# A change to a kernel

A Trainium2 kernel in raw Bass. Each change is traced through the code before it is run; then its result is given, and at the end why.

## The inputs

From the reference program:

~~~python
D_MODEL = 1024
BATCH = 1
SEQ = 512
DEPTH = 2
DEC_BATCH = 8
DEC_SEQ = 4
PAST_LEN = 4096
PAGE_SIZE = 128
D_MIX = 2 * D_MODEL
D_CONV = D_MIX // 2
D_SSD = D_MIX - D_CONV
SSD_HEAD_DIM = 64
SSD_HEADS = D_SSD // SSD_HEAD_DIM
SSD_GROUPS = 2
SSD_HEADS_PER_GROUP = SSD_HEADS // SSD_GROUPS
SSD_STATE = 128
SSD_CONV = 4
SSD_CHUNK = 128
SHORT_CONV = 3
D_XBC = D_SSD + 2 * SSD_GROUPS * SSD_STATE
D_IN_PROJ = 3 * D_CONV + D_SSD + D_XBC + SSD_HEADS
D_FF = 2816
N_EXPERTS = 8
TOP_K = 2
D_FF_EXPERT = D_FF // TOP_K
N_DENSE = (DEPTH + 1) // 2
N_MOE = DEPTH // 2
EPS = 1e-6
kernel_name = 'hymba_style_shortconv_ssd_hybrid_step'
~~~

The reference program's inputs, by name, type and shape:

~~~text
x_prompt: float32 [1, 512, 1024]
x_sample: float32 [8, 4, 1024]
c_prompt: float32 [1, 1024]
c_sample: float32 [8, 1024]
state_conva: float32 [2, 8, 2, 1024]
state_convb: float32 [2, 8, 3, 1536]
state_ssm: float32 [2, 8, 16, 64, 128]
ada_w: float32 [2, 1024, 6144]
ada_b: float32 [2, 6144]
norm_pre_mix: float32 [2, 1024]
norm_post_mix: float32 [2, 1024]
norm_pre_ffn: float32 [2, 1024]
norm_post_ffn: float32 [2, 1024]
w_in: float32 [2, 1024, 5648]
w_out: float32 [2, 2048, 1024]
conva_w: float32 [2, 3, 1024]
convb_w: float32 [2, 4, 1536]
convb_b: float32 [2, 1536]
dt_bias: float32 [2, 16]
a_log: float32 [2, 16]
d_skip: float32 [2, 16]
ssd_norm: float32 [2, 1024]
ffd_w_gate: float32 [1, 1024, 2816]
ffd_w_up: float32 [1, 1024, 2816]
ffd_w_down: float32 [1, 2816, 1024]
moe_router: float32 [1, 1024, 8]
moe_w_gate: float32 [1, 8, 1024, 1408]
moe_w_up: float32 [1, 8, 1024, 1408]
moe_w_down: float32 [1, 8, 1408, 1024]
~~~

## The kernel

This version passes the check below. Parts that the changes do not touch are left out, as marked.

~~~python
from contextlib import ExitStack
import numpy as np
import concourse.bass as bass
from concourse import mybir
ALU = mybir.AluOpType
ACT = mybir.ActivationFunctionType
F32 = mybir.dt.float32
F32R = mybir.dt.float32r
AX_X = mybir.AxisListType.X
P = 128
D = 1024
KT = D // P
SEQ = 512
NB, TS = 8, 4
NS = NB * TS
T = SEQ + NS
HALF = T // 2
DEPTH = 2
HEADS, HD, NST = 16, 64, 128
GROUPS = 2
GH = HEADS // GROUPS
GT = KT // GROUPS
CH = 128
NCH = SEQ // CH
XBC = 12
FT = 11
NE = 8
NEXP = (2, NE)
CAP = 256
CAPT = CAP // P
MAXU = (2 * T + NE * (CAP - 1)) // CAP
SLAB = KT * P
# ... lines 33 to 43 stand in the diff
        out[name] = (at, at + n)
        at += n
    return out, at
PACK, NPACK = columns(("ada_b", MODS), ("pre_mix", KT), ("post_mix", KT), ("pre_ffn", KT), ("post_ffn", KT),
# ... lines 48 to 51 left out
N_XBC, N_MIX, N_GU, N_DOWN = XBC, 4 * KT, 2 * FT, KT
EP = (N_GU + N_DOWN) // 2
LAYER_PAIRS = (N_XBC + N_MIX + 2 * KT) // 2 + NEXP[0] * EP
class Tally:
    def __init__(self, sem, engine):
        self.sem, self.engine, self.base, self.n = sem, engine, 0, 0
    def step(self, ins):
        ins.then_inc(self.sem, 1)
        self.n += 1
    def settle(self):
        self.engine.wait_ge(self.sem, self.base + self.n)
    def enter(self, i, each):
        outer = (self.base, self.n, each)
        self.base, self.n = self.base + self.n + i * each, 0
        return outer
    def leave(self, outer, times):
        base, n, each = outer
        assert self.n == each, (self.n, each)
        self.base, self.n = base, n + times * each
def hybrid_decoder(nc, xT, cT, pack, const, count, w_router, s_conva, s_convb, s_ssm, w_ada, w_xbc, w_mix, w_out, w_gu0, w_dn0, w_gu1,
# ... lines 72 to 74 left out
    with ExitStack() as ctx:
        def sb(name, shape, dt=F32, where=ctx):
            return where.enter_context(nc.sbuf_tensor(name, shape, dt))
        def sem(name):
            return ctx.enter_context(nc.semaphore(name))
        raw = sb("raw", [P, 2, SLABMAX])
# ... lines 81 to 92 stand in the diff
        coef = sb("coef", [P, KT, NM])
        comb = sb("comb", [P, 5, NE])
        usb = sb("usb", [P, XBC, NB, 3 + TS])
        h_hi = sb("h_hi", [P, KT, T], F32R)
# ... lines 97 to 102 stand in the diff
            mix = sb("mix", [P, XBC + KT, T], F32, mixer)
            usa = sb("usa", [P, KT, NB, 2 + TS], F32, mixer)
        with ExitStack() as narrow:
            nar_hi = sb("nar_hi", [P, KT * HEADS], F32R, narrow)
# ... lines 107 to 111 left out
        with ExitStack() as routed:
            htok_hi = sb("htok_hi", [P, NCH + 1, D], F32R, routed)
            htok_lo = sb("htok_lo", [P, NCH + 1, D], F32R, routed)
            G = sb("G", [P, NCH + 1, CAP], F32R, routed)
# ... lines 116 to 118 left out
            place = sb("place", [P, NCH + 1, NE], F32, routed)
# ... lines 120 to 131 left out
        ps = ctx.enter_context(nc.psum_tensor("ps", [P, 8, 512], F32))
# ... lines 133 to 135 left out
        def prm(layer, name):
            a, b = PACK[name]
            return par[:, layer, a:b]
        def view(buf, at, *shape):
            v = buf[:, at:at + int(np.prod(shape))]
            if len(shape) == 2:
                v = v.rearrange("p (a b) -> p a b", a=shape[0])
            if len(shape) == 3:
                v = v.rearrange("p (a b c) -> p a b c", a=shape[0], b=shape[1])
            return v
# ... lines 146 to 149 left out
        def over(v, n):
            return v.unsqueeze(len(v.shape)).broadcast_to([*v.shape, n])
        ident, tri, ones = con("ident"), con("tri"), con("ones").to_broadcast([P, P])
        x = view(xreg, 0, KT, T)
# ... lines 154 to 159 stand in the diff
        xdt = view(xreg, 3072, GH * HD)
        xe = view(xreg, 3584, GH * HD)
        Bt = view(xreg, 4096, NST)
        cbm = view(xreg, 4224, CH)
# ... lines 164 to 183 left out
        cum = view(wreg, 5923, 5, HEADS)
# ... lines 185 to 189 left out
        nbp = view(wreg, 6419, XBC, 3)
# ... lines 191 to 216 left out
        PRIME = 2
# ... lines 218 to 220 left out
        hi_split = sem("hi_split")
# ... lines 222 to 228 stand in the diff
        sq_ready, stat_done, rstd_ready = sem("sq_ready"), sem("stat_done"), sem("rstd_ready")
# ... lines 230 to 232 left out
        narhi_ready, nar_ready, nar_done, nar_taken = (sem("narhi_ready"), sem("nar_ready"), sem("nar_done"),
                                                       sem("nar_taken"))
        dt_done, dt_x, dt_e, dA_ready = sem("dt_done"), sem("dt_x"), sem("dt_e"), sem("dA_ready")
        conv_done, xbc_ready = sem("conv_done"), sem("xbc_ready")
# ... lines 237 to 243 left out
        seq_in = [sem("seq_in0"), sem("seq_in1")]
# ... lines 245 to 251 stand in the diff
        y_out, staged, units_free = sem("y_out"), sem("staged"), sem("units_free")
# ... lines 253 to 261 left out
        FIRST, USES = [], []
        pair = 0
        for L in range(DEPTH):
# ... lines 265 to 269 left out
        def narrow_of(L, nth):
            return {(0, 0): (prm(0, "w_dt"), 1), (1, 0): (prm(1, "w_dt"), 2), (1, 1): (router[:, :], 3)}.get((L, nth))
# ... lines 272 to 279 stand in the diff
        block = ctx.enter_context(nc.Block())
# ... lines 281 to 285 left out
        def _(sp):
            sp.dma_start(cond[:, :, :].rearrange("p k b -> p (k b)"), cT).then_inc(params_in, 16)
# ... lines 288 to 290 left out
            sp.dma_start(xreg[:, :], xT).then_inc(x_in, 16)
# ... lines 292 to 295 left out
            for L in range(DEPTH):
# ... lines 297 to 311 left out
                else:
                    sp.wait_ge(table_ready, 1)
                    n = sp.value_load(units[0:1, 0:1], min_val=1, max_val=MAXU)
                    with sp.Fori(0, n) as u:
                        e = sp.value_load(units[0:1, bass.ds(u + 1, 1)], min_val=0, max_val=NE - 1)
                        m0 = u * EP + first["exp"]
                        def load_for_unit(m, odd, i, src, cols, back=2):
                            for s in range(2):
                                to, landed, _ = unit_raw(u, odd, i, s)
                                sp.wait_ge(lo_split, m * 2 + (s + 1 + PRIME - 2 * back))
                                sp.dma_start(to[:, 0:cols], src(s)).then_inc(landed, 16)
# ... lines 323 to 330 left out
            sp.dma_start(yT, xreg[:, :]).then_inc(y_out, 16)
# ... lines 332 to 359 stand in the diff
                    pool.wait_ge(chunk_pe, i + (KT * L + 1))
                    for j in range(GT):
                        nc.gpsimd.tensor_copy(x_st[j], mix[:, (i % 2) * GT + j, bass.ds((i // 2) * CH, CH)])
                    nc.gpsimd.tensor_copy(B_st, mix[:, i % 2 + B0, bass.ds((i // 2) * CH, CH)])
                    nc.gpsimd.tensor_copy(dA_st, dA[:, i // 2, bass.ds((i % 2) * GH, GH)]).then_inc(staged, 1)
# ... lines 365 to 367 left out
                    for g in range(GROUPS):
                        pool.wait_ge(seq_new, i * 2 + (g + 1 + 2 * NB * L))
                        pool.dma_start(o_ss[L, i, g], S0[:, g, :]).then_inc(seq_out[g], 16)
# ... lines 371 to 402 stand in the diff
            def hi(m, s, cols, where=None):
                src, landed, value = where or (raw[:, s, :], raw_landed[s], m * 16 + 16)
                act.wait_ge(landed, value)
                act.wait_ge(slabs_used, m * 2 + (s + 1))
                nc.scalar.copy(whi[:, s, 0:cols], src[:, 0:cols]).then_inc(hi_split, 1)
            def used(m, s):
                act.wait_ge(slabs_used, m * 2 + (s + 1 + PRIME))
# ... lines 410 to 412 left out
            def make_rstd(idx, n, to):
# ... lines 414 to 418 left out
                nc.scalar.activation(to, to, ACT.Exp, scale=-0.5).then_inc(rstd_ready, 1)
            def modulate(L, nth, shift):
                act.wait_ge(smp_ready, 2 * L + nth + 1)
                nc.scalar.copy(h_hi[:, :, SEQ:T], smp).then_inc(hhi_ready, 1)
                if narrow_of(L, nth):
                    w, _ = narrow_of(L, nth)
# ... lines 425 to 443 left out
            for L in range(DEPTH):
# ... lines 445 to 458 left out
                with act.Fori(0, N_XBC // 2) as i:
                    for s in range(2):
                        t = i * 2 + s
                        used(i + first["xbc"], s)
                        act.wait_ge(conv_done, t + (1 + (XBC + KT) * L))
                        nc.scalar.copy(halves(ub[:, 3:3 + T]), bank(s)).then_inc(taken[s], 1)
                        hi(i + (first["xbc"] + 1), s, SLAB)
                        act.wait_ge(conv_done, t + (2 + (XBC + KT) * L))
                        nc.scalar.activation(mix[:, t, :], acc, ACT.Silu).then_inc(xbc_ready, 1)
# ... lines 468 to 476 left out
                with act.Fori(0, KT) as i:
                    mA, mB = i * 2 + first["mix"], i * 2 + (first["mix"] + 1)
                    used(mA, 0)
                    nc.scalar.copy(halves(gc_s), bank(0)).then_inc(taken[0], 1)
# ... lines 481 to 487 left out
                    act.wait_ge(taken[0], mB + 2)
# ... lines 489 to 491 left out
                    nc.scalar.copy(halves(mix[:, i + XBC, :]), bank(1)).then_inc(taken[1], 1)
                    hi(mB + 1, 1, SLAB)
                act.wait_ge(taken[1], first["outA"] + 1)
                load_silu()
                with act.Fori(0, KT) as k:
                    nc.scalar.activation(mix[:, k + XBC, :], mix[:, k + XBC, :], ACT.Silu).then_inc(gz_ready, 1)
# ... lines 498 to 512 stand in the diff
                    make_rstd(NORMS * L + GATE + g, D // GROUPS, rg[g])
                with act.Fori(0, KT // 4) as i:
                    for s in range(2):
                        for odd in range(2):
                            gated_upper(i * 2 + s, odd)
# ... lines 518 to 524 stand in the diff
                        used(i + first["outB"], s)
                        if ahead:
                            hi(i + (first["outB"] + 1), s, SLAB)
                        act.wait_ge(taken[s], i + (first["outB"] + 2))
# ... lines 529 to 541 left out
                def gate_up(m0, j, cols, ta, tb, gate, hid, where=lambda s: None):
# ... lines 543 to 545 left out
                    nc.scalar.activation(ta, gate, ACT.Silu).then_inc(taken[0], 1)
                    if cols == SLAB:
                        hi(m + 1, 1, cols, where(1))
                    act.wait_ge(taken[1], m + 2)
# ... lines 550 to 629 left out
        def _(dve):
            st = Tally(dve_steps, dve)
            v = nc.vector
            def lo(m, s, cols, where=None):
                dve.wait_ge(hi_split, m * 2 + (s + 1))
                src = where[0] if where else raw[:, s, :]
                v.tensor_tensor(wlo[:, s, 0:cols], src[:, 0:cols], whi[:, s, 0:cols].bitcast(F32), ALU.subtract
                                ).then_inc(lo_split, 1)
# ... lines 638 to 697 left out
            def convolve(weights, taps, i, windows, tails, bias, before):
                n = weights.shape[-1] // taps
                o = 4 - taps
                st.step(v.tensor_copy(windows[:, i, :, taps - 1:taps - 1 + TS], seqs(ub[:, 3 + SEQ:3 + T])))
                st.step(v.tensor_copy(tails[:, i, :], ub[:, 3 + SEQ - (taps - 1):3 + SEQ]))
                before()
                st.settle()
                for j in range(taps):
                    w = weights[:, bass.ds(i + j * n, 1)]
                    a_p, a_s = ub[:, o + j:o + j + SEQ], windows[:, i, :, j:j + TS]
                    if j == 0:
                        st.step(v.tensor_scalar(acc[:, 0:SEQ], a_p, w, bias, ALU.mult, ALU.add))
                        st.step(v.tensor_scalar(seqs(acc[:, SEQ:T]), a_s, w, bias, ALU.mult, ALU.add))
                    else:
                        st.settle()
                        st.step(v.scalar_tensor_tensor(acc[:, 0:SEQ], a_p, w, acc[:, 0:SEQ], ALU.mult, ALU.add))
                        last = v.scalar_tensor_tensor(seqs(acc[:, SEQ:T]), a_s, w, seqs(acc[:, SEQ:T]), ALU.mult,
                                                      ALU.add)
                        if j < taps - 1:
                            st.step(last)
                last.then_inc(conv_done, 1)
            dve.sem_inc(lo_split, PRIME)
            dve.sem_inc(taken[0], 1)
            dve.sem_inc(taken[1], 1)
            dve.sem_inc(conv_done, 1)
            dve.sem_inc(xbc_ready, 1)
            dve.sem_inc(hid_ready, 1)
# ... lines 725 to 756 stand in the diff
                link(v.memset(sp_x, 0.0))
                dve.wait_ge(dt_done, L + 1)
                bias = prm(L, "dt_bias").unsqueeze(1).broadcast_to([P, NCH, HEADS])
# ... lines 760 to 773 left out
                link(v.scalar_tensor_tensor(dA, dt_t, -1.0, expA.unsqueeze(1).broadcast_to([P, 5, HEADS]), ALU.mult,
# ... lines 775 to 790 stand in the diff
                dve.wait_ge(cum_done, L + 1)
                st.step(v.tensor_copy(cum[:, 0:NCH, :], ps[:, 7, 0:64].rearrange("p (c h) -> p c h", c=NCH)))
                link(v.tensor_copy(cum[0:NS, NCH, :], ps[0:NS, 7, 128:144]))
                st.step(v.tensor_tensor(wend[:, 0:NCH, :], ps[:, 7, 64:128].rearrange("p (c h) -> p c h", c=NCH),
                                        cum[:, 0:NCH, :], ALU.subtract))
                v.tensor_tensor(wend[0:NS, NCH, :], ps[0:NS, 7, 144:160], cum[0:NS, NCH, :], ALU.subtract
# ... lines 797 to 803 stand in the diff
                                        con("tri_seq")[0:NS].unsqueeze(1).broadcast_to([NS, GROUPS, NS]), ALU.mult))
                xT_s = ps[0:NS, 4:6, :].rearrange("p a (h d) -> p (a h) d", d=HD)
                st.step(v.tensor_tensor(xdt_s[0:NS].rearrange("p (h d) -> p h d", h=HEADS), xT_s,
                                        over(dt_t[0:NS, NCH, :], HD), ALU.mult))
# ... lines 808 to 820 left out
                with dve.Fori(0, KT) as i:
                    outer = st.enter(i, 7 + 7 + 2 + 2 + 3)
# ... lines 823 to 848 left out
                    dve.wait_ge(conv_done, i + (XBC + 2 + (XBC + KT) * L))
                    v.tensor_tensor(halves(ya_f), bank(0), halves(acc), ALU.mult).then_inc(taken[0], 1)
# ... lines 851 to 864 left out
                    for j in range(GT):
                        y = mix[:, (i % 2) * GT + j, bass.ds(c * CH, CH)]
                        ins = v.scalar_tensor_tensor(y, y, prm(L, "d_skip")[:, bass.ds((i % 2) * GT + j, 1)],
# ... lines 868 to 870 left out
                    ins.then_inc(units_free, 1)
# ... lines 872 to 880 left out
                with dve.Fori(0, KT) as k:
                    dve.wait_ge(gz_ready, k + (KT * L + 1))
                    v.tensor_tensor(mix[:, k, :], mix[:, k, :], mix[:, k + XBC, :], ALU.mult).then_inc(gy_ready, 1)
# ... lines 884 to 890 stand in the diff
                    if k < KT:
# ... lines 892 to 902 left out
                for s in range(2):
                    dve.wait_ge(taken[s], first["outB"] + 1)
                def second_half(i, ahead):
                    for s in range(2):
                        used(i + first["outB"], s)
                        m_k = halves(x[:, i * 2 + s, :])
                        v.tensor_tensor(m_k, m_k, bank(s), ALU.add).then_inc(taken[s], 1)
                        if ahead:
                            lo(i + (first["outB"] + 1), s, SLAB)
                with dve.Fori(0, KT // 2 - 1) as i:
# ... lines 913 to 922 stand in the diff
                    link(v.memset(pr, 0.0))
# ... lines 924 to 927 left out
                    v.tensor_tensor(pr, pr, over(pm, NE), ALU.subtract).then_inc(router_x, 1)
# ... lines 929 to 982 left out
                def gate_up(m0, tiles, j, cols, ta, tb, up, hi_of, lo_of, where=lambda s: None):
                    m = m0 + j
                    lo(m + 1, 0, cols, where(0))
                    dve.wait_ge(taken[0], m + 2)
                    used(m, 1)
                    dve.wait_ge(hid_ready, tiles + j + 1)
                    v.tensor_tensor(tb, up, ta, ALU.mult).then_inc(taken[1], 1)
# ... lines 990 to 994 left out
                    if cols != SLAB:
# ... lines 996 to 1002 stand in the diff
                        gate_up(m0, tiles, FT - 1, SLABMAX, halves(ta), halves(tb), bank(1), hid_hi, hid_lo)
                        def down(j, cols):
                            for s in range(2):
                                dve.wait_ge(hid_ready, tiles + (FT + 1))
                                used(m0 + FT + j, s)
# ... lines 1008 to 1020 stand in the diff
                    def make_places(u):
                        for src, to in ((comb, own_comb), (place, own_place)):
                            ut.step(v.tensor_tensor(own8[:, :, :], src[:, :, :],
                                                    is_expert[:, bass.ds(u, 1), :].broadcast_to([P, NCH + 1, NE]),
# ... lines 1025 to 1031 left out
                        v.tensor_tensor(G[:, :, :], iota.unsqueeze(1).broadcast_to([P, NCH + 1, CAP]),
                                        over(own_place[:, :], CAP), ALU.is_equal).then_inc(G_ready, 1)
                    def ye_rest(u, k, s):
                        dve.wait_ge(yehi_ready, u * KT + (k + 1))
                        for c in range(CAPT):
                            ins = v.scalar_tensor_tensor(ye_lo[:, s, c * P:(c + 1) * P], ps[:, 2 * s + 1, c * P:(c + 1) * P],
                                                         cj[:, c:c + 1], ye_hi[:, s, c * P:(c + 1) * P].bitcast(F32),
                                                         ALU.mult, ALU.subtract)
                        ins.then_inc(ye_ready, 1)
                    def add(u, k, s):
                        dve.wait_ge(scattered, u * KT + (k + 1))
                        dve.wait_ge(f_cleared, 1)
                        dve.wait_ge(f_added, u * KT + PRIME)
                        f_k = halves(f_routed[:, k, :])
                        v.tensor_tensor(f_k, f_k, ps[:, 4 + 2 * s:6 + 2 * s, 0:HALF], ALU.add).then_inc(f_added, 1)
                    dve.sem_inc(f_added, PRIME)
# ... lines 1048 to 1050 left out
                    with dve.Fori(0, n) as u:
# ... lines 1052 to 1079 left out
                        for j in range(N_DOWN // 2):
                            down(j, j == 0, j < N_DOWN // 2 - 1)
                        ye_rest(u, KT - 1, 1)
                        for s in range(2):
                            add(u, KT - 2 + s, s)
# ... lines 1085 to 1091 stand in the diff
            def slab(m, s, kt, a_hi, a_lo, tile=None):
                pe.wait_ge(lo_split, m * 2 + (s + 1 + PRIME))
                pe.wait_ge(taken[s], m + 1)
                n = 0
                for k in range(kt):
                    if tile:
                        pe.wait_ge(tile[0], tile[1] + k + 1)
                    for w, a in ((whi, a_hi), (whi, a_lo), (wlo, a_hi)):
                        for half in range(2):
                            ins = mm(ps[:, 2 * s + half, 0:HALF], w[:, s, k * P:(k + 1) * P],
# ... lines 1102 to 1117 stand in the diff
                    pe.wait_ge(sq_ready, 5 * KT * L + base + n + 1)
                    for half in range(2):
                        ins = mm(to[:, half, :], ones, src(k)[:, half * HALF:(half + 1) * HALF], start=(n == 0),
                                 stop=(n == len(ks) - 1))
                ins.then_inc(stat_done, 1)
            def by_token(L, nth, to):
# ... lines 1124 to 1126 left out
                for k in range(KT):
                    pe.wait_ge(h_ready, (2 * L + nth) * KT + k + 1)
                    for m, (w, a) in enumerate(((nar_hi, h_hi), (nar_hi, h_lo), (nar_lo, h_hi))):
                        for half in range(2):
                            ins = mm(ps[0:n, 4 + half, 0:HALF], w[:, n * k:n * (k + 1)],
                                     a[:, k, half * HALF:(half + 1) * HALF], start=(k + m == 0),
                                     stop=(k == KT - 1 and m == 2))
                ins.then_inc(nar_done, 1)
                pe.wait_ge(nar_taken, count)
                for c in range(NCH + 1):
                    rows = CH if c < NCH else NS
                    ins = mm(to[0:rows, n * c:n * (c + 1)], nar_t[0:n, c * CH:c * CH + rows], ident[0:n, 0:n],
# ... lines 1139 to 1162 stand in the diff
                mm(ps[:, 7, 64:128], ones, dA_p, start=True, stop=True)
                mm(ps[0:NS, 7, 128:144], con("tri_seq")[0:NS], dA[0:NS, NCH, :], start=True, stop=True)
# ... lines 1165 to 1175 stand in the diff
                    nc.tensor.transpose(ps[0:NS, 6, g * P:(g + 1) * P], mix[:, B0 + g, SEQ:T], ident)
                for g in range(GROUPS):
                    mm(ps[0:NS, 6, 256 + NS * g:256 + NS * (g + 1)], mix[:, B0 + g, SEQ:T], mix[:, C0 + g, SEQ:T],
                       start=True, stop=True)
                for h in range(HEADS):
                    ins = mm(ps[:, 7, NS * h:NS * (h + 1)], dA[0:NS, NCH, h:h + 1].to_broadcast([NS, P]),
                             con("tri_seq")[0:NS], start=True, stop=True)
                ins.then_inc(smp_pe, 1)
                pe.wait_ge(smp_G, L + 1)
                for h in range(HEADS):
                    a = HD * (h % 2)
                    ins = mm(ps[a:a + HD, 6, (h // 2) * NS:(h // 2 + 1) * NS], xdt_s[0:NS, h * HD:(h + 1) * HD],
                             E_s[0:NS, h, :], start=True, stop=True)
                ins.then_inc(smp_y, 1)
                if L == 0:
                    pe.sem_inc(chunk_pe, 1)
                with pe.Fori(0, NCH) as c:
                    for g in range(GROUPS):
# ... lines 1194 to 1201 left out
                        for gg in range(GROUPS):
                            pe.wait_ge(seq_in[gg], i * 16 + (16 + 16 * (NB + 1) * L))
# ... lines 1204 to 1207 left out
                        for h in range(GH):
                            ins = mm(ps[:, 4 + h // 4, (h % 4) * CH:(h % 4 + 1) * CH],
                                     dA_st[:, h:h + 1].to_broadcast([P, P]), tri, start=True, stop=True)
                        ins.then_inc(chunk_pe, 1)
# ... lines 1212 to 1215 left out
                        for h in range(GH):
                            a = HD * (h % 2)
                            to = ps[a:a + HD, 7, (h // 2) * CH:(h // 2 + 1) * CH]
                            mm(to, xdt[:, h * HD:(h + 1) * HD], E[:, h, :], start=True, stop=False)
                            mm(to, S[:, g, h * HD:(h + 1) * HD], Ce[:, h, :], start=False, stop=True)
                        mm(ps[:, 6, :], Bt, xe, start=True, stop=True).then_inc(chunk_y, 1)
                        for gg in range(GROUPS):
                            ins = mm(ps[:, 4 + gg, :], Bm[0:NS, gg * NST:(gg + 1) * NST],
                                     xe_s[0:NS, gg * GH * HD:(gg + 1) * GH * HD], start=True, stop=True)
                        ins.then_inc(seq_pe, 1)
                        slab(mB, 1, KT, h_hi, h_lo)
# ... lines 1227 to 1238 stand in the diff
                        slab(i + first["outA"], s, KT, ya_hi, ya_lo)
                slab(first["outB"], 0, KT, h_hi, h_lo, (yb_ready, KT * L))
                slab(first["outB"], 1, KT, h_hi, h_lo)
                with pe.Fori(1, KT // 2) as i:
                    for s in range(2):
# ... lines 1244 to 1253 stand in the diff
                        with pe.Fori(0, FT) as j:
                            slab(m0 + j, 0, KT, h_hi, h_lo)
                            slab(m0 + j, 1, KT, h_hi, h_lo)
                        with pe.Fori(0, N_DOWN // 2) as j:
# ... lines 1258 to 1267 stand in the diff
                    rows = CH if c < NCH else NS
# ... lines 1269 to 1276 left out
                    for part, h in enumerate((h_hi, h_lo)):
                        if c:
                            pe.wait_ge(tok_taken, 2 * c - 1 + part)
                        for k in range(KT):
                            ins = nc.tensor.transpose(ps[0:rows, 2 * part + k // 4, (k % 4) * P:(k % 4 + 1) * P],
                                                      h[:, k, c * CH:c * CH + rows].bitcast(F32), ident)
                        ins.then_inc(tok_turned, 1)
# ... lines 1284 to 1286 left out
                def unit_slab(m, s, kt, a_hi, a_lo):
                    pe.wait_ge(lo_split, m * 2 + (s + 1 + PRIME))
                    pe.wait_ge(taken[s], m + 1)
                    n = 0
                    for k in range(kt):
                        for w, a in ((whi, a_hi), (whi, a_lo), (wlo, a_hi)):
                            ins = mm(ps[:, 2 * s, 0:CAP], w[:, s, k * P:(k + 1) * P], a[:, k, 0:CAP], start=(n == 0),
                                     stop=(n == 3 * kt - 1))
                            n += 1
                    ins.then_inc(slabs_used, 1)
                with pe.Fori(0, n_of) as u:
# ... lines 1298 to 1303 left out
                    ins.then_inc(G_turned, 1)
# ... lines 1305 to 1384 left out
    for L in range(DEPTH):
# ... lines 1386 to 1451 left out
~~~

## The check

Each version is built for the chip and then run in the instruction-level simulator with its race detector on. The run must end, and the outputs must be finite and agree with the reference within bounds. A version can fail by a data race, a semaphore race, a deadlock, NaN or inf, wrong values, a read of memory that it has not written, or a refusal by the build. The simulator fills memory that was never written with NaN and refuses most reads of bytes that still belong to an earlier tile.

## Change 1, to the kernel above

~~~diff
--- before.py
+++ after.py
@@ -33,11 +33,11 @@
 SLABMAX = FT * P
 EPS = 1e-6
 MODS = 6 * KT
-ADA_SLOTS = 4
 NM = 1 + NB
 NG = 2 * MODS // 4
-MOD_AT = {(0, "pre_mix"): (4, 5), (0, "cum"): (6,), (0, "gate"): (7,), (0, "post_mix"): (8, 9), (0, "pre_ffn"): (10, 11),
-          (0, "post_ffn"): (20, 21), (1, "pre_mix"): (22, 23)}
+SUP, ADA_FIRST, ADA_RING = 4, KT, 4
+SUPT = 4 * SUP
+EARLY, GAP = 0, 3
 def columns(*fields):
     at, out = 0, {}
     for name, n in fields:
@@ -81,12 +81,11 @@
         whi = sb("whi", [P, 2, SLABMAX], F32R)
         wlo = sb("wlo", [P, 2, SLABMAX], F32R)
         with ExitStack() as conditioning:
-            adaw = sb("adaw", [P, ADA_SLOTS, 512], F32, conditioning)
+            modT = sb("modT", [P, SUPT, 32], F32, conditioning)
         raw_b0 = sb("raw_b0", [P, 2 * SLAB])
         cst = sb("cst", [P, NCONST])
         par = sb("par", [P, DEPTH, NPACK])
         cond = sb("cond", [P, KT, 32])
-        modT = sb("modT", [P, 4, 32])
         router = sb("router", [P, KT * NE])
         mod = sb("mod", [P, DEPTH, MODS, NM])
         warm = sb("warm", [P, 1])
@@ -97,6 +96,10 @@
         h_lo = sb("h_lo", [P, KT, T], F32R)
         xreg = sb("xreg", [P, KT * T])
         wreg = sb("wreg", [P, 6480])
+        with ExitStack() as first_mods:
+            adaw0 = sb("adaw0", [P, ADA_FIRST, SUP * 512], F32, first_mods)
+        with ExitStack() as other_mods:
+            adaw = sb("adaw", [P, ADA_RING, SUP * 512], F32, other_mods)
         with ExitStack() as mixer:
             ya_hi = sb("ya_hi", [P, KT, T], F32R, mixer)
             ya_lo = sb("ya_lo", [P, KT, T], F32R, mixer)
@@ -154,6 +157,10 @@
         xs = mix[:, 0:KT, :]
         z = mix[:, XBC:XBC + KT, :]
         B0, C0 = KT, KT + GROUPS
+        win_in_b = mix[:, XBC + KT - 1, 0:XBC * NB * 3]
+        win_in_a = mix[:, XBC + KT - 1, XBC * NB * 3:XBC * NB * 3 + KT * NB * 2]
+        win_out_b = view(xreg, 3072, XBC * NB * 3)
+        win_out_a = view(xreg, 3072 + XBC * NB * 3, KT * NB * 2)
         E = view(xreg, 0, GH, CH)
         Ce = view(xreg, 1024, GH, CH)
         S = view(xreg, 2048, GROUPS, GH * HD)
@@ -222,7 +229,7 @@
         lo_split = sem("lo_split")
         slabs_used = sem("slabs_used")
         taken = [sem("taken0"), sem("taken1")]
-        ada_landed = [sem("ada_landed%d" % q) for q in range(ADA_SLOTS)]
+        ada_landed = [sem("ada_landed%d" % q) for q in range(ADA_FIRST)]
         ada_used = sem("ada_used")
         ada_out = sem("ada_out")
         cond_ready = sem("cond_ready")
@@ -245,7 +252,8 @@
         seq_out = [sem("seq_out0"), sem("seq_out1")]
         gz_ready, gy_ready, ybf_ready, ybhi_ready, yb_ready = (sem("gz_ready"), sem("gy_ready"), sem("ybf_ready"),
                                                                sem("ybhi_ready"), sem("yb_ready"))
-        windows_in, windows_out, state_out, x_back, spill_out = (sem("windows_in"), sem("windows_out"),
+        win_landed, win_packed, windows_in = sem("win_landed"), sem("win_packed"), sem("windows_in")
+        windows_out, state_out, x_back, spill_out = (sem("windows_out"),
                                                                  sem("state_out"), sem("x_back"), sem("spill_out"))
         hidhi_ready, hid_ready = sem("hidhi_ready"), sem("hid_ready")
         logits_done, router_x, router_e = sem("logits_done"), sem("router_x"), sem("router_e")
@@ -272,8 +280,12 @@
         NORMS = 6
         PRE_MIX, GATE, POST_MIX, PRE_FFN, POST_FFN = 0, 1, 3, 4, 5
         SQ = {PRE_MIX: 0, GATE: 8, POST_MIX: 16, PRE_FFN: 24, POST_FFN: 32}
-        def mod_bank(place, n):
-            return {"cum": 6, "gate": 4, "post_ffn": 4 + n % 2}.get(place, 6 + n % 2)
+        def ada_slot(M, k):
+            if M == EARLY:
+                return adaw0[:, k, :], ada_landed[k], 16
+            return adaw[:, k % ADA_RING, :], ada_landed[k % ADA_RING], 16 + 16 * (2 * (M - 1) + k // ADA_RING + 1)
+        def mod_bank(M):
+            return 4 if M % 3 == 2 else 6
         def sums(idx):
             b = 4 + 2 * (idx % 2)
             return ps[:, b:b + 2, 0:HALF]
@@ -332,28 +344,31 @@
             sp.wait_ge(y_out, 16)
         @block.gpsimd
         def _(pool):
-            def ada_load(n):
-                for k in range(KT):
-                    pool.wait_ge(ada_used, n * KT + (k + 1))
-                    pool.dma_start(adaw[:, k % ADA_SLOTS, :], w_ada[n, k]).then_inc(ada_landed[k % ADA_SLOTS], 16)
-            def ada_loads(L, place):
-                for n in MOD_AT.get((L, place), ()):
-                    ada_load(n)
-            with pool.Fori(0, 4) as n:
-                ada_load(n)
+            def ada_load(M, ks):
+                for k in ks:
+                    to, landed, _ = ada_slot(M, k)
+                    if M != EARLY:
+                        pool.wait_ge(ada_used, KT * M + k - ADA_RING + 1)
+                    pool.dma_start(to.rearrange("p (n c) -> p n c", n=SUP),
+                                   w_ada[SUP * M:SUP * (M + 1), k].rearrange("n p c -> p n c")).then_inc(landed, 16)
+            ada_load(EARLY, range(KT))
             for L in range(DEPTH):
                 if L:
                     pool.wait_ge(x_ready, 2 * KT * L)
                     pool.dma_start(x_spill, xreg[:, :]).then_inc(spill_out, 16)
-                ada_loads(L, "pre_mix")
-                pool.dma_start(usb[:, :, :, 0:3], s_convb[L].rearrange("p (k b t) -> p k b t", k=XBC, b=NB)
-                               ).then_inc(windows_in, 16)
-                pool.dma_start(usa[:, :, :, 0:2], s_conva[L].rearrange("p (k b t) -> p k b t", k=KT, b=NB)
-                               ).then_inc(windows_in, 16)
-                ada_loads(L, "cum")
+                pool.dma_start(win_in_b, s_convb[L]).then_inc(win_landed, 16)
+                pool.dma_start(win_in_a, s_conva[L]).then_inc(win_landed, 16)
+                ada_load(3 * L + 1, range(ADA_RING))
+                pool.wait_ge(win_landed, 32 * (L + 1))
+                nc.gpsimd.tensor_copy(usb[:, :, :, 0:3], win_in_b.rearrange("p (k b t) -> p k b t", k=XBC, b=NB)
+                                      ).then_inc(windows_in, 1)
+                nc.gpsimd.tensor_copy(usa[:, :, :, 0:2], win_in_a.rearrange("p (k b t) -> p k b t", k=KT, b=NB)
+                                      ).then_inc(windows_in, 1)
                 pool.wait_ge(h_ready, (2 * L + 1) * KT)
                 for g in range(GROUPS):
                     pool.dma_start(S0[:, g, :], s_ssm[L, 0, g]).then_inc(seq_in[g], 16)
+                ada_load(3 * L + 1, range(ADA_RING, KT))
+                ada_load(3 * L + 2, range(KT))
                 pool.wait_ge(xbc_ready, XBC * (L + 1) + 1)
                 pool.wait_ge(dA_ready, L + 1)
                 with pool.Fori(0, KT) as i:
@@ -371,32 +386,31 @@
                     for g in range(GROUPS):
                         pool.wait_ge(seq_out[g], i * 16 + (16 + 16 * NB * L))
                         pool.dma_start(S0[:, g, :], s_ssm[L, (i + 1) % NB, g]).then_inc(seq_in[g], 16)
-                ada_loads(L, "gate")
                 pool.wait_ge(ya_ready, KT * (L + 1))
                 pool.wait_ge(units_free, (KT + 1) * (L + 1))
                 pool.dma_start(o_sp[L], xreg[:, 2048:3072]).then_inc(state_out, 16)
-                pool.dma_start(o_as[L].rearrange("p (k b t) -> p k b t", k=KT, b=NB), usa[:, :, :, TS:TS + 2]
-                               ).then_inc(windows_out, 16)
-                pool.dma_start(o_bs[L].rearrange("p (k b t) -> p k b t", k=XBC, b=NB), usb[:, :, :, TS:TS + 3]
-                               ).then_inc(windows_out, 16)
+                nc.gpsimd.tensor_copy(win_out_b.rearrange("p (k b t) -> p k b t", k=XBC, b=NB), usb[:, :, :, TS:TS + 3]
+                                      ).then_inc(win_packed, 1)
+                nc.gpsimd.tensor_copy(win_out_a.rearrange("p (k b t) -> p k b t", k=KT, b=NB), usa[:, :, :, TS:TS + 2]
+                                      ).then_inc(win_packed, 1)
+                pool.wait_ge(win_packed, 2 * (L + 1))
+                pool.dma_start(o_bs[L], win_out_b).then_inc(windows_out, 16)
+                pool.dma_start(o_as[L], win_out_a).then_inc(windows_out, 16)
                 pool.dma_start(o_ap[L], nap.rearrange("p k t -> p (k t)")).then_inc(windows_out, 16)
                 pool.dma_start(o_bp[L], nbp.rearrange("p k t -> p (k t)")).then_inc(windows_out, 16)
                 pool.wait_ge(stat_done, NORMS * L + GATE + 2)
                 if L:
                     pool.wait_ge(spill_out, 16 * L)
                 pool.dma_start(z.rearrange("p k t -> p (k t)"), x_spill if L else xT).then_inc(x_back, 16)
-                ada_loads(L, "post_mix")
-                ada_loads(L, "pre_ffn")
+                if L == 0:
+                    pool.wait_ge(slabs_used, FIRST[0]["outB"] * 2 + PRIME)
+                    ada_load(GAP, range(KT))
                 pool.wait_ge(windows_out, 64 * (L + 1))
                 if L:
                     pool.wait_ge(x_ready, (2 * L + 1) * KT)
                     pool.dma_start(iota, count).then_inc(iota_in, 16)
                     pool.wait_ge(table_ready, 1)
                     nc.gpsimd.memset(f_routed, 0.0).then_inc(f_cleared, 1)
-                if L == 0:
-                    with pool.Fori(0, N_DOWN) as n:
-                        ada_load(n + NG // 2)
-                ada_loads(L, "post_ffn")
         @block.scalar
         def _(act):
             st = Tally(act_steps, act)
@@ -498,15 +512,17 @@
                 with act.Fori(0, KT) as k:
                     act.wait_ge(gy_ready, k + (KT * L + 1))
                     nc.scalar.activation(mix[:, k + XBC, :], mix[:, k, :], ACT.Square).then_inc(sq_ready, 1)
-                act.wait_ge(state_out, 16 * (L + 1))
                 def first_half(i, s):
                     used(i + first["outA"], s)
+                    if isinstance(i, int) and (i, s) == (1, 1):
+                        act.wait_ge(state_out, 16 * (L + 1))
+                        act.wait_ge(windows_out, 64 * (L + 1))
                     nc.scalar.copy(halves(x[:, i * 2 + s, :]), bank(s)).then_inc(taken[s], 1)
                     hi(i + (first["outA"] + 1), s, SLAB)
                 def gated_upper(i, s):
                     act.wait_ge(ybf_ready, i * 2 + (s + 1 + KT * L))
                     nc.scalar.copy(h_hi[:, i * 2 + s, :], yb_t[s]).then_inc(ybhi_ready, 1)
-                with act.Fori(0, KT // 4) as i:
+                for i in range(KT // 4):
                     for s in range(2):
                         first_half(i, s)
                 for g in range(GROUPS):
@@ -518,7 +534,6 @@
                         first_half(i + KT // 4, s)
                 for g in range(GROUPS):
                     act.wait_ge(seq_in[g], 16 * (NB + 1) * (L + 1))
-                act.wait_ge(windows_out, 64 * (L + 1))
                 act.wait_ge(yb_ready, KT * (L + 1))
                 def second_half(i, ahead):
                     for s in range(2):
@@ -725,32 +740,22 @@
             for s in range(2):
                 lo(0, s, SLAB)
             dve.wait_ge(params_in, 64)
-            def ada_take(L, n, g, b):
-                dve.wait_ge(ada_used, n * KT + (KT + ADA_SLOTS))
-                dve.wait_ge(ada_out, n + 1)
-                rows = ps[0:32, b, :].rearrange("p (t r b) -> p t r b", t=4, r=4)
-                for r in range(4):
-                    st.step(v.transpose(modT[32 * r:32 * r + 32, :, :], rows[:, :, r, :]))
+            def ada_take(M):
+                L, t = M // 3, M % 3 * SUPT
+                dve.wait_ge(ada_used, KT * (M + 1))
+                if M:
+                    dve.wait_ge(ada_out, M)
+                st.step(v.transpose(modT[:, :, :], ps[:, mod_bank(M), :].rearrange("p (t b) -> p t b", t=SUPT)))
                 st.settle()
-                v.tensor_tensor(mod[:, L, bass.ds(g * 4, 4), :], modT[:, :, 0:NM],
-                                over(prm(L, "ada_b")[:, bass.ds(g * 4, 4)], NM), ALU.add).then_inc(ada_out, 1)
-            def ada_takes(L, place):
-                for n in MOD_AT.get((L, place), ()):
-                    ada_take(n // (NG // 2), n, n % (NG // 2), mod_bank(place, n))
-                    dve.wait_ge(ada_out, n + 2)
-            with dve.Fori(0, 4) as n:
-                outer = st.enter(n, 4)
-                ada_take(0, n, n, 6)
-            st.leave(outer, 4)
+                v.tensor_tensor(mod[:, L, t:t + SUPT, :], modT[:, :, 0:NM], over(prm(L, "ada_b")[:, t:t + SUPT], NM),
+                                ALU.add).then_inc(ada_out, 1)
+            ada_take(EARLY)
             for L in range(DEPTH):
                 first = FIRST[L]
+                dve.wait_ge(ada_out, 3 * L + 1)
                 if L == 0:
-                    dve.wait_ge(ada_out, 4 + 1)
                     dve.wait_ge(x_in, 16)
-                else:
-                    dve.wait_ge(ada_out, 22 + 1)
                 modulate(L, 0, PRE_MIX, "pre_mix", 0, 1)
-                ada_takes(L, "pre_mix")
                 dve.wait_ge(h_ready, (2 * L + 1) * KT)
                 narrow_take(L, 0)
                 link(v.memset(ub[:, 0:3], 0.0))
@@ -775,16 +780,19 @@
                                             ALU.mult))
                 v.tensor_tensor(dA_s[0:NS], dA[0:NS, NCH:NCH + 1, :].broadcast_to([NS, NB, HEADS]),
                                 over(con("in_seq")[0:NS], HEADS), ALU.mult).then_inc(dA_ready, 1)
-                dve.wait_ge(windows_in, 32 * (L + 1))
-                with dve.Fori(0, N_XBC // 2) as i:
-                    outer = st.enter(i, 2 * 9)
-                    for s in range(2):
-                        t = i * 2 + s
-                        dve.wait_ge(taken[s], i + (first["xbc"] + 2))
-                        convolve(prm(L, "convb"), 4, t, usb, nbp, prm(L, "convb_b")[:, bass.ds(t, 1)],
-                                 lambda: dve.wait_ge(xbc_ready, t + (XBC * L + 1)))
-                        lo(i + (first["xbc"] + 1), s, SLAB)
-                st.leave(outer, N_XBC // 2)
+                dve.wait_ge(windows_in, 2 * (L + 1))
+                for part in range(2):
+                    with dve.Fori(0, N_XBC // 4) as i:
+                        outer = st.enter(i, 2 * 9)
+                        for s in range(2):
+                            t = i * 2 + (s + part * (N_XBC // 2))
+                            m = i + (first["xbc"] + part * (N_XBC // 4))
+                            dve.wait_ge(taken[s], m + 2)
+                            convolve(prm(L, "convb"), 4, t, usb, nbp, prm(L, "convb_b")[:, bass.ds(t, 1)],
+                                     lambda: dve.wait_ge(xbc_ready, t + (XBC * L + 1)))
+                            lo(m + 1, s, SLAB)
+                    st.leave(outer, N_XBC // 4)
+                    ada_take(3 * L + 1 + part)
                 if L:
                     dve.wait_ge(spill_out, 16 * L)
                 link(v.memset(wend, 0.0))
@@ -797,7 +805,6 @@
                                 ).then_inc(cum_x, 1)
                 dve.wait_ge(cum_e, L + 1)
                 link(v.tensor_tensor(wend, wend, dt_t, ALU.mult))
-                ada_takes(L, "cum")
                 dve.wait_ge(smp_pe, L + 1)
                 st.step(v.tensor_copy(Bt_s[0:NS], ps[0:NS, 6, 0:256]))
                 st.step(v.tensor_tensor(cbm_s[0:NS], ps[0:NS, 6, 256:320].rearrange("p (g t) -> p g t", g=GROUPS),
@@ -884,7 +891,6 @@
                 dve.wait_ge(gy_ready, KT * (L + 1))
                 for s in range(2):
                     lo(first["outA"] + 1, s, SLAB)
-                ada_takes(L, "gate")
                 for s in range(2):
                     lo(first["outA"] + 2, s, SLAB)
                 for k in range(KT + 1):
@@ -913,10 +919,11 @@
                     second_half(i, True)
                 second_half(KT // 2 - 1, L == 0)
                 dve.wait_ge(x_back, 16 * (L + 1))
+                dve.wait_ge(ada_out, 3 * L + 3)
                 residual(L, POST_MIX, "post_mix", 2, x, z, sq)
-                ada_takes(L, "post_mix")
                 modulate(L, 1, PRE_FFN, "pre_ffn", 3, 4)
-                ada_takes(L, "pre_ffn")
+                if L == 0:
+                    ada_take(GAP)
                 if L:
                     dve.wait_ge(h_ready, (2 * L + 2) * KT)
                     narrow_take(L, 1)
@@ -996,7 +1003,6 @@
                         lo(m + 1, 1, cols, where(1))
                 if L == 0:
                     with dve.Fori(0, NEXP[0]) as e:
-                        outer2 = st.enter(e, 4 * N_DOWN // 2)
                         m0, tiles = e * EP + first["exp"], e * FT
                         with dve.Fori(0, FT - 1) as j:
                             gate_up(m0, tiles, j, SLAB, halves(ta), halves(tb), bank(1), hid_hi, hid_lo)
@@ -1008,13 +1014,9 @@
                                 f_k = halves(f[:, j * 2 + s, :])
                                 v.tensor_tensor(f_k, f_k, bank(s), ALU.add).then_inc(taken[s], 1)
                                 lo(m0 + FT + 1 + j, s, cols)
-                            ada_take(1, e * (N_DOWN // 2) + j + NG // 2, e * (N_DOWN // 2) + j, 6)
                         with dve.Fori(0, N_DOWN // 2 - 1) as j:
-                            outer = st.enter(j, 4)
                             down(j, SLABMAX)
-                        st.leave(outer, N_DOWN // 2 - 1)
                         down(N_DOWN // 2 - 1, SLAB)
-                    st.leave(outer2, NEXP[0])
                     residual(L, POST_FFN, "post_ffn", 5, f[:, :, :], x, sq)
                 else:
                     ut = Tally(unit_steps, dve)
@@ -1085,7 +1087,6 @@
                     v.memset(own8[:, :, :], 0.0).then_inc(units_over, 1)
                     dve.wait_ge(units_over, 1)
                     residual(L, POST_FFN, "post_ffn", 5, f_routed, x, f[:, :, :])
-                ada_takes(L, "post_ffn")
         @block.tensor
         def _(pe):
             mm = nc.tensor.matmul
@@ -1102,16 +1103,17 @@
                                      a[:, k, half * HALF:(half + 1) * HALF], start=(n < 2), stop=(n >= 6 * kt - 2))
                             n += 1
                 ins.then_inc(slabs_used, 1)
-            def ada_group(n, b, strict=True, ks=range(KT)):
-                if ks[0] == 0:
-                    pe.wait_ge(ada_out, n + (1 if strict else 0))
+            def ada_pieces(M, ks):
+                if M and 0 in ks:
+                    pe.wait_ge(ada_out, M - 1 if M % 3 == 2 else M)
                 for k in ks:
-                    pe.wait_ge(ada_landed[k % ADA_SLOTS], n * (16 * KT // ADA_SLOTS) + (16 * (k // ADA_SLOTS) + 16))
-                    mm(ps[0:32, b, :], cond[:, k, :], adaw[:, k % ADA_SLOTS, :], start=(k == 0), stop=(k == KT - 1)
-                       ).then_inc(ada_used, 1)
-            def ada_groups(L, place):
-                for n in MOD_AT.get((L, place), ()):
-                    ada_group(n, mod_bank(place, n), n % 2 == 0)
+                    at, landed, value = ada_slot(M, k)
+                    pe.wait_ge(landed, value)
+                    for r in range(SUP):
+                        ins = mm(ps[32 * r:32 * r + 32, mod_bank(M), :].rearrange("p (t c) -> p t c", t=SUPT),
+                                 cond[:, k, :], at.rearrange("p (t c) -> p t c", t=SUPT)[:, :, 32 * r:32 * r + 32],
+                                 start=(k == 0), stop=(k == KT - 1))
+                    ins.then_inc(ada_used, 1)
             def sums_of(L, idx, src, ks, base):
                 to = sums(idx)
                 for n, k in enumerate(ks):
@@ -1139,24 +1141,19 @@
                              start=True, stop=True)
                 return ins
             pe.sem_inc(slabs_used, PRIME)
-            pe.sem_inc(ada_used, ADA_SLOTS)
-            pe.sem_inc(ada_out, 1)
             pe.wait_ge(cond_ready, 1)
-            with pe.Fori(0, 2) as n:
-                ada_group(n, 6)
             sums_of(0, PRE_MIX, lambda k: sq[:, k, :], range(KT), SQ[PRE_MIX])
-            with pe.Fori(2, 4) as n:
-                ada_group(n, 6)
+            ada_pieces(EARLY, range(KT))
             for L in range(DEPTH):
                 first = FIRST[L]
                 if L:
-                    pe.wait_ge(ada_out, 21 + 2)
                     sums_of(L, PRE_MIX, lambda k: sq[:, k, :], range(KT), SQ[PRE_MIX])
-                ada_groups(L, "pre_mix")
                 by_token(L, 0, ps[:, 5, :]).then_inc(dt_done, 1)
-                with pe.Fori(0, N_XBC // 2) as i:
+                for i in range(N_XBC // 2):
                     for s in range(2):
                         slab(i + first["xbc"], s, KT, h_hi, h_lo)
+                        at = (i % 3) * 3 + 2 * s
+                        ada_pieces(3 * L + 1 + i // 3, range(at, min(at + 2 - s, KT)))
                 pe.wait_ge(dA_ready, L + 1)
                 dA_p = dA[:, 0:NCH, :].rearrange("p c h -> p (c h)")
                 mm(ps[:, 7, 0:64], tri, dA_p, start=True, stop=True)
@@ -1165,11 +1162,9 @@
                 mm(ps[0:NS, 7, 144:160], con("same_seq")[0:NS], dA[0:NS, NCH, :], start=True, stop=True)
                 mm(ps[:, 7, 160:288], con("ones")[0:NS].to_broadcast([NS, P]), dA_s[0:NS].rearrange("p b h -> p (b h)"), start=True, stop=True
                    ).then_inc(cum_done, 1)
-                ada_groups(L, "cum")
                 pe.wait_ge(xbc_ready, XBC * (L + 1) + 1)
                 pe.wait_ge(cum_e, L + 1)
-                if L == 0:
-                    pe.wait_ge(ada_out, 6 + 2)
+                pe.wait_ge(ada_out, 3 * L + 3)
                 for k in range(KT):
                     nc.tensor.transpose(ps[0:NS, 4 + k // GT, (k % GT) * P:(k % GT + 1) * P], mix[:, k, SEQ:T], ident)
                 for g in range(GROUPS):
@@ -1227,12 +1222,9 @@
                 pe.wait_ge(ya_ready, KT * (L + 1))
                 for s in range(2):
                     slab(first["outA"], s, KT, ya_hi, ya_lo)
-                ada_groups(L, "gate")
                 for s in range(2):
                     slab(first["outA"] + 1, s, KT, ya_hi, ya_lo)
                 for g in range(GROUPS):
-                    if L == 0 and g == 1:
-                        pe.wait_ge(ada_out, 7 + 2)
                     sums_of(L, GATE + g, lambda k: z[:, k, :], range(GT * g, GT * (g + 1)), SQ[GATE] + GT * g)
                 with pe.Fori(2, KT // 2) as i:
                     for s in range(2):
@@ -1244,10 +1236,11 @@
                         slab(i + first["outB"], s, KT, h_hi, h_lo)
                 sums_of(L, POST_MIX, lambda k: sq[:, k, :], range(KT), SQ[POST_MIX])
                 pe.wait_ge(rstd_ready, NORMS * L + POST_MIX + 1)
-                ada_groups(L, "post_mix")
+                if L == 0:
+                    ada_pieces(GAP, range(KT // 2))
                 sums_of(L, PRE_FFN, lambda k: sq[:, k, :], range(KT), SQ[PRE_FFN])
-                ada_groups(L, "pre_ffn")
                 if L == 0:
+                    ada_pieces(GAP, range(KT // 2, KT))
                     pe.wait_ge(h_ready, 2 * KT)
                     with pe.Fori(0, NEXP[0]) as e:
                         m0 = e * EP + first["exp"]
@@ -1258,10 +1251,7 @@
                             for s in range(2):
                                 pe.wait_ge(hid_ready, e * FT + (FT + 1))
                                 slab(m0 + FT + j, s, FT, hid_hi, hid_lo)
-                                ada_group(e * (N_DOWN // 2) + j + NG // 2, 6, ks=range(s * KT // 2, (s + 1) * KT // 2))
-                    pe.wait_ge(ada_out, 19 + 2)
                     sums_of(L, POST_FFN, lambda k: sq[:, k, :], range(KT), SQ[POST_FFN])
-                    ada_groups(L, "post_ffn")
                     continue
                 by_token(L, 1, ps[:, 7, :]).then_inc(logits_done, 1)
                 for c in range(NCH + 1):
~~~

### Trace

1. Hunks in order, no judgement.
- Constants: `MOD_AT` and `ADA_SLOTS` go; `SUP`=4, `SUPT`=16, `ADA_FIRST`=8, `ADA_RING`=4, `EARLY`=0, `GAP`=3 arrive.
- SBUF: `modT` [P,16,32] takes the conditioning scope; `adaw0` [P,8,2048] and `adaw` [P,4,2048] get scopes that close just before `mixer`.
- Views: `win_in_*` in `mix` row 19; `win_out_*` in `xreg` from 3072.
- Semaphores: eight `ada_landed`; `win_landed` and `win_packed` are new; `ada_slot` and `mod_bank` (6, or 4 when M%3==2).
- Pool: loads of whole supergroups, packed window copies, one gap load, FFN loads removed.
- Act: `state_out` and `windows_out` waits move into `first_half`, whose first loop is unrolled.
- DVE: `ada_take(M)`; the xbc loop is cut in two; other takes are removed.
- PE: `ada_pieces` writes four 32-partition strips; the xbc loop is unrolled with pieces; the gap pieces surround PRE_FFN.

2. Mod coverage. M=0 gives layer 0 tiles 0..15, M=1 16..31, M=2 32..47, and M=3..5 do the same for layer 1. `MODS`=48 is covered. PRE_MIX needs tiles 0..15, and `dve.wait_ge(ada_out, 3 * L + 1)` asks for 1 and 4. Both are reached: EARLY first, GAP fourth.

3. Piece schedule. `at = (i % 3) * 3 + 2 * s`. i=0 gives 0,1 then 2; i=1 gives 3,4 then 5; i=2 gives 6,7 then `range(8, 8)`, empty. i=3..5 repeat for the next M. Each M gets k=0..7 once, and `ada_used` rises 8 per M, which matches `KT * (M + 1)`.

4. Landing values. EARLY slot 0 ends at 16. M=1 k=0 asks 16+16*1=32, k=4 asks 48, and M=2 k=0 asks 64. M=5 k=7 on slot 3 asks 16+16*(8+1+1)=176: one EARLY plus ten ring loads. The M=1 k=4 load waits `ada_used` >= 9, so k=0 has been consumed and two loads never share one slot's count in flight.

5. Strips. The output starts at 0, 32, 64 or 96 with 32 stationary columns, so each `start=True` clears only its own quadrant of the bank. The rhs is [P,16,32], 512 columns. The result is one 2 KiB bank, and one 128-partition transpose by 32x32 blocks turns it into `modT`. Legal on what is printed.

6. Banks. EARLY uses 6 after `sums(0)` in 4 and 5. M=1 uses 6 and M=2 uses 4. `by_token` used 4 with `nar_taken` waited before the xbc loop. `pe.wait_ge(ada_out, 3 * L + 3)` guards 4 and 6 before the sample transposes. GAP uses 6 while `sums(PRE_FFN)` with idx 4 uses 4 and 5. `sums(POST_MIX)` with idx 3 uses 6 and 7, but `rstd_ready` is waited before GAP. No clash is seen.

7. Could the split xbc loop deadlock? PE at i=1 needs M=1 k=4, which the pool loads after `h_ready` and slot 0's use; both come earlier. `ada_take(1)` stands after `lo` for i=2, so PE can finish k=7. M=2 needs `ada_out` >= 1 from EARLY. No cycle.

8. Windows in. 288+128=416 of 544 columns fit in row 19. The row begins 34816+19*2176=76160 bytes past the overlay's base, above `adaw0`'s 65536. z reaches row 19 only in the mix loop, after DVE has waited `windows_in`. The location of `sq` is left out, so layer 1's row 19 against it cannot be settled.

9. Windows out. Columns 3072..3487 of `xreg` overlap `x` rows 5 and 6. Act writes row 3 first under the moved waits at (1,1); rows 0..2 end at 1631, below both 2048 and 3072. The pool packs after `ya_ready` and `units_free`, when the last chunk is consumed. Closed by `act.wait_ge(windows_out, 64 * (L + 1))`.

10. Overlay bytes. `first_mods`, `other_mods`, `mixer` and `narrow` are sibling scopes, each freed before the next. So `adaw0`, `adaw`, `ya_hi` and `nar_hi` all start at one base. `adaw` slot 0 is bytes 0..8191. `ya_hi` and `ya_lo` are 17408 each. `nar_hi` is [P,128], bytes 0..511.

11. `adaw` against `adaw0`: M=1 k=0 waits `ada_used` >= 8+0-4+1=5, so `adaw0` slot 0 is used; k=3 waits 8. `mix` rows 0..14 overlap `adaw0` slots 4..7, but act writes them after PE's xbc slabs, which follow EARLY. `ya` is written after M=2, and GAP waits for all outA slabs before reusing the region. These close.

12. `adaw` against `nar_hi`: is anything holding the M=1 load back while the narrow weights live at the base? In layer 0, `narrow_of(0, 0)` is `w_dt`. Act's `modulate` splits it into `nar_hi` after `act.wait_ge(smp_ready, ...)`, which follows `ada_take(EARLY)` on DVE, thus `ada_used` >= 8. PE then reads `w[:, s...]` as `nar_hi` in `by_token(0, 0, ...)`. The pool's `ada_load(3 * L + 1, range(ADA_RING))` comes before its `h_ready` wait. Its k=0 wait is `ada_used` >= 5, met while EARLY is still being multiplied.

13. Follow it. The DMA of `w_ada` into bytes 0..8191 starts around `ada_used`=5. Act writes bytes 0..511 some time after 8. Act waits no `ada_landed`; the pool waits no `narhi_ready`, `nar_done` or `h_ready` here. PE waits `ada_landed[0]` >= 32 only in `ada_pieces(1, ...)`, after `by_token`. So the DMA write is unordered with act's write and with PE's reads. If the DMA lands first, `nar_hi` destroys part of M=1 k=0; if last, it destroys the dt weights. The act split's exact line is left out, but a split made earlier would meet `adaw0` slot 0, at the same bytes.

14. Layer 1 repeats it: the pool passes `x_ready` >= 16, M=4 k=0 waits `ada_used` >= 29, and slot 0 is filled while `narrow_of(1, 0)` is split and read. Before the change, `adaw` lay in the conditioning scope over `raw_b0`, away from `nar_hi`. `modT` there now is last used at `ada_take(5)`, before the units.

15. Weighing. Counts, banks and windows hold on the printed lines. The unordered sharing of base bytes between `adaw` slot 0 and `nar_hi` exists on every schedule and is met first, in layer 0 before the xbc loop. Damaged values would follow, but the race detector should report first. What remains uncertain is the allocator's placement: siblings are taken to share the base, which the freed-on-exit contexts indicate. The forecast is a data race.

Verdict before the run: it fails with a data race (chance of passing: 14 in 100).

### Result

The version failed with a data race.

~~~text
RaceCondition: Single-core race (core 0)
WRITE(nar_hi) without proper synchronization with prior op WRITE(adaw) that updates ada_landed0 to 32, but this WRITE only waited on ada_landed0 >= 16. The prior op is SDMA packets on SWDGE queue 0 (qPoolDynamic) engines 0,1,2,3,4,5,6,7,8,9,10,11,12,13,14,15 (#10 on engine 0).
Prior Instruction I-545 :  PL DMACopy wait:S[ada_used]>=5 out=[dt.float32@adaw_set:[[8192, 128], [512, 4], [1, 512]]] in=[dt.float32@w_ada_set+2097152:[[512, 128], [524288, 4], [1, 512]]] queue=qPoolDynamic mode=Copy oob_is_err=True cce_op=AluOpType.bypass single_packet=False ant_dge_precooked=False  update:S[ada_landed0]+=16
Current Instruction I-981 : ACT TensorCopy out=[dt.float32r@nar_hi_set:[[128, 128], [1, 128]]] in=[dt.float32@par_set+180:[[680, 128], [1, 128]]]  update:S[narhi_ready]++1
~~~

## Trying a fix

Steps 12 to 14 found this. I-545 is the M=1, k=0 load, released at `ada_used` 5 and raising `ada_landed0` to 32; I-981 is the layer 0 `nar_hi` split, ordered only behind 16. The pool must wait for `dt_done`, raised after `by_token`'s last narrow reads.

~~~diff
--- before.py
+++ after.py
@@ -359,4 +359,5 @@
                 pool.dma_start(win_in_b, s_convb[L]).then_inc(win_landed, 16)
                 pool.dma_start(win_in_a, s_conva[L]).then_inc(win_landed, 16)
+                pool.wait_ge(dt_done, L + 1)
                 ada_load(3 * L + 1, range(ADA_RING))
                 pool.wait_ge(win_landed, 32 * (L + 1))
~~~

`by_token` raises `dt_done` once per layer, after its matmuls and transposes, so both layers' narrow data is dead before a ring slot is refilled. It needs only the previous `mod` tiles, never M=3L+1, and the window copies are needed only at the xbc loop, so no cycle arises. All ring counts stay. The remaining risk is a second fault in the unprinted overlay views, which the first report hid. Chance of passing: 69 in 100.

The patched version passed the check.

The run confirms the wait on `dt_done` for the check; the patched version was not run on a chip. It cures the fault, giving up the overlap of the first four M=3L+1 loads, and of the window copies behind them, with `by_token`. "must wait" is too strong: separate bytes would also do. "both layers' narrow data is dead" holds for `w_dt` alone: the router split follows `ada_take(5)`. "only at the xbc loop" is false: `usa` serves the mix loop.

## Why change 1 failed

The rule comes from the message, and the Trainium skill's DMA page agrees: only the full completion count shows that a DMA has landed. A wait for the EARLY load says nothing of the next one. Before the change `adaw` shared no bytes with the narrow weights.

A chip can be harmed, depending on when the DMA lands: before the copy, between the copy and PE's reads, or, harmlessly, after them.

The trace in hindsight. The forecast was right. Steps 12 and 13 decided it, and step 10 supplies the shared base and byte ranges; the message bears out its assumption about placement.

Recounted and correct are 176 for M=5 k=7, byte 76160 for row 19, `mix` rows 0..14 over `adaw0`, 29 for M=4 k=0, and x rows 5 and 6 under the output windows.

Step 12 misquotes PE's narrow read: `by_token` prints `w[:, n * k:n * (k + 1)]`, not `w[:, s...]`. Step 8's doubt about `sq` rested on left-out lines, and step 12's order of the narrow split partly did. The patched version leaves `win_in_*` unchanged, so that doubt is settled for the check only.

To carry over. When a buffer refilled by DMA is moved into a scope that shares bytes with other scopes, list every other tenant of those bytes. Either order the refill after the tenant's last access, or order the tenant's first write after the refill has landed and has been read for the last time; a wait for the previous fill is not enough, and a wait for the refill's own landing alone would let the tenant overwrite data that is still to be read.
